# A change to a kernel

A Trainium2 kernel in Tile for eight cores. Each change is traced through the code before it is run; then its result is given, and at the end why.

## The inputs

From the reference program:

~~~python
D_MODEL = 1024
BATCH = 1
SEQ = 1024
DEPTH = 1
HEAD_DIM = 64
W_FOX = (D_MODEL * 3 // 8) // HEAD_DIM * HEAD_DIM
N_HEADS_FOX = W_FOX // HEAD_DIM
CONV_CH = D_MODEL // 4
W_DIL = D_MODEL - W_FOX - CONV_CH
N_HEADS_DIL = W_DIL // HEAD_DIM
DILATION_PAIRS = ((128, 1), (512, 4), (2048, 16))
CONV_K = 31
FFN_CONV_K = 3
D_FF = ((8 * D_MODEL // 3 + 127) // 128) * 128
Q_BLOCK = 128
EPS = 1e-6
OFF_QA = 0
OFF_KA = OFF_QA + W_FOX
OFF_VA = OFF_KA + W_FOX
OFF_FA = OFF_VA + W_FOX
OFF_QB = OFF_FA + N_HEADS_FOX
OFF_KB = OFF_QB + W_DIL
OFF_VB = OFF_KB + W_DIL
OFF_GV = OFF_VB + W_DIL
OFF_GG = OFF_GV + CONV_CH
N_IN = OFF_GG + CONV_CH
kernel_name = 'hybrid_fox_dilated_conformer_convffn'
_first_inputs = setup_float32
_narrow_inputs = setup_float32
~~~

The reference program's inputs, by name, type and shape, before any split over the cores:

~~~text
x: bfloat16 [1, 1024, 1024]
ln1_g: bfloat16 [1, 1024]
w_in: bfloat16 [1, 1024, 2822]
b_forget: bfloat16 [1, 6]
g_out_fox: bfloat16 [1, 384]
g_out_dil: bfloat16 [1, 384]
conv_w: bfloat16 [1, 31, 256]
conv_b: bfloat16 [1, 256]
cnorm_g: bfloat16 [1, 256]
cnorm_b: bfloat16 [1, 256]
w_o: bfloat16 [1, 1024, 1024]
ln2_g: bfloat16 [1, 1024]
w_up: bfloat16 [1, 1024, 5632]
ffn_conv_w: bfloat16 [1, 3, 5632]
ffn_conv_b: bfloat16 [1, 5632]
w_down: bfloat16 [1, 2816, 1024]
g_final: bfloat16 [1024]
~~~

## The kernel

This version passes the check below.

~~~python
from contextlib import ExitStack
import numpy as np
import ml_dtypes
import concourse.bass as bass
from concourse import mybir
from concourse.libnrt import PhysicalAddress
from concourse.replica_groups import get_dma_mask_from_physical, logical_to_physical_core_id
bf = mybir.dt.bfloat16
f32 = mybir.dt.float32
f16 = mybir.dt.float16
A = mybir.AluOpType
F = mybir.ActivationFunctionType
EPS = 1e-6
NEG = -60000.0
NF = 22
def input_shard_spec():
    return {}
def _count(delta):
    c = ((delta >= 0) & (delta <= 128)).astype(np.int64)
    c += (delta >= 0) & (delta <= 512) & (delta % 4 == 0)
    c += (delta >= 0) & (delta <= 2048) & (delta % 16 == 0)
    return c
SLOTS = [[0, 3, 4, 7], [1, 2, 5, 6]]
def _tables():
    p = np.arange(128)
    bft = ml_dtypes.bfloat16
    ma = np.zeros((2, 128, 1024), np.float32)
    mb = np.zeros((4, 128, 2560), np.float32)
    def mask(dil, delta):
        c = _count(delta) if dil else (delta >= 0).astype(np.int64)
        return np.where(c > 0, np.log(np.maximum(c, 1)), NEG)
    for dil in range(2):
        ma[dil] = mask(dil, p[:, None] - (np.arange(1024)[None] - 896))
        for par in range(2):
            o = 0
            for j in range(4):
                n = 256 * (j + 1)
                q = SLOTS[par][j] * 128 + p
                mb[dil * 2 + par][:, o:o + n] = mask(dil, q[:, None] - np.arange(n)[None])
                o += n
    eye = np.eye(128, dtype=np.float32)
    ids = np.zeros((2, 128, 256), np.float32)
    ids[0, :, 0:128] = eye
    ids[1, :, 128:256] = eye
    flags = np.zeros((8, 128, 8), np.float32)
    for r in range(8):
        flags[r, :, 0] = 1 - r % 2
        flags[r, :, 1] = r % 2
        flags[r, :, 2] = 1.0 if r < 4 else 0.0
        flags[r, :, 3] = 0.0 if r == 0 else 1.0
        flags[r, :, 4] = EPS
        flags[r, :, 5] = -0.5
        flags[r, :, 6] = 1.0
    hsel = np.zeros((16, 52), np.float32)
    for r in range(8):
        for t in range(2):
            for r2 in range(8):
                hsel[2 * r + t, 2 * r2 + t] = r // 4 == r2 // 4
    for i in range(2):
        for t in range(2):
            for c, r in ((0, 0), (1, 1), (2, 3)):
                hsel[2 * (4 * i + r) + t, 16 + 2 * (3 * i + c) + t] = 1
            for c, rs in ((0, (0, 1)), (2, (2, 3))):
                for r in rs:
                    hsel[2 * (4 * i + r) + t, 28 + 2 * (3 * i + c) + t] = 1
            hsel[2 * (4 * i + 2) + t, 40 + 2 * (3 * i + 1) + t] = 1
    return dict(
        hsel=hsel.astype(bft),
        ma=ma.astype(np.float16), mb=mb.astype(np.float16), ids=ids.astype(bft), flags=flags,
        eye=eye.astype(bft),
        tri=np.triu(np.ones((128, 128), np.float32)).astype(bft),
        gone=np.ones((128, 128), np.float32),
    )
def kernel(tc, ins, outs):
    nc = tc.nc
    x = ins["x"][0]
    w_in = ins["w_in"][0]
    T = _tables()
    D = {k: nc.inline_tensor(v, name="tb_" + k) for k, v in T.items()}
    pid = nc.sync.partition_id()
    snap = nc.sync.snap
    dil = snap(pid // 4)
    par = snap(pid % 2)
    r4 = snap(pid % 4)
    ha = snap(r4 + (r4 + 2) // 3)
    hb = snap((r4 // 2) * 4 + 1)
    GR = [list(range(8))]
    SYNC = mybir.DependencyInfo(mybir.DependencyClass.Sync, mybir.DependencyReason.DATA)
    def tie(a, b):
        tc.add_manual_dep(a.ins, b.ins.name, SYNC)
    persist = tc.sbuf_pool(name="persist", bufs=1, side="left")
    with persist as pp, tc.sbuf_pool(name="big", bufs=1, side="right", reuse_waits="tile") as pb:
        wo = pp.tile([128, 8, 1024], bf, name="wo")
        wup = pp.tile([128, 8, 5632], bf, name="wup")
        eye = pp.tile([128, 128], bf, name="eye")
        ones = pp.tile([128, 128], bf, name="ones")
        flg = pp.tile([128, 8], f32, name="flg")
        gone = pp.tile([128, 128], f32, name="gone")
        dum2 = pp.tile([128, 1], f32, name="dum2")
        mhalf = pp.tile([128, 1], f32, name="mhalf")
        vec1 = pp.tile([128, 90], f32, name="vec1")
        vech = pp.tile([128, 4], f32, name="vech")
        vec2 = pp.tile([128, 176], f32, name="vec2")
        xw = pp.tile([128, 8, 160], bf, name="xw")
        yT = pp.tile([128, 8, 130], bf, name="yT")
        xp = pp.tile([128, 8, 130], f32, name="xp")
        src = pp.tile([128, 9, 128], bf, name="src")
        yt = pp.tile([128, 8, 128], bf, name="yt")
        yh = pp.tile([16, 128], bf, name="yh")
        hsel = pp.tile([16, 52], bf, name="hsel")
        hg = pp.tile([16, 16], f32, name="hg")
        s0, s1, nfox, hfl = (flg[:, i:i + 1] for i in range(4))
        one1 = pp.tile([128, 1], f32, name="one1")
        onec = one1[:, 0:1]
        CW, G1, G2, GO, CB, NG, NB = 0, 62, 70, 78, 84, 86, 88
        def rstd(out, sums, n, np_=128):
            nc.vector.tensor_scalar(out=out, in0=sums, scalar1=1.0 / n, scalar2=EPS, op0=A.mult, op1=A.add)
            w = out.shape[-1]
            nc.gpsimd.tensor_tensor(out=out, in0=out, in1=mhalf[0:np_, :].to_broadcast([np_, w]), op=A.pow)
        def col_sums(col, chunks, parts):
            for i, (c0, w) in enumerate(parts):
                for k, c in enumerate(chunks):
                    nc.tensor.matmul(col[0:w, i:i + 1], lhsT=c[:, c0:c0 + w], rhs=ones[:, 0:1], start=(k == 0), stop=(k == len(chunks) - 1))
        def col_rstd(pool, col, parts, n, tag):
            rs = [pool.tile([w, 1], f32, name=f"{tag}r{i}") for i, (c0, w) in enumerate(parts)]
            for i, (c0, w) in enumerate(parts):
                rstd(rs[i][:], col[0:w, i:i + 1], n, w)
            return rs
        def diags(pool, rs, parts, name, **kw):
            ds = [pool.tile([w, w], f32, name=f"{name}d{i}", **kw) for i, (c0, w) in enumerate(parts)]
            for i, (c0, w) in enumerate(parts):
                nc.vector.tensor_scalar(out=ds[i][:], in0=eye[0:w, 0:w], scalar1=rs[i][:, 0:1], scalar2=None, op0=A.mult)
            return ds
        def spread(out, ds, parts):
            for i, (c0, w) in enumerate(parts):
                nc.tensor.matmul(out[:, c0:c0 + w], lhsT=gone[0:w, :], rhs=ds[i][:], start=True, stop=True)
        def rstd_rows(pool, out, col, chunks, parts, n, tag):
            col_sums(col, chunks, parts)
            spread(out, diags(pool, col_rstd(pool, col, parts, n, tag), parts, tag), parts)
        right = ExitStack()
        with (
            tc.sbuf_pool(name="ph1", bufs=1, side="left") as p1,
            tc.psum_pool(name="ps1", bufs=1) as ps,
        ):
            st1 = p1.tile([90, 128], bf, name="st1")
            st2 = p1.tile([88, 2, 128], bf, name="st2")
            wc = p1.tile([128, 8, 512], bf, name="wc")
            ma = p1.tile([128, 1024], f16, name="ma")
            mb = p1.tile([128, 2560], f16, name="mb")
            ids = p1.tile([128, 256], bf, name="ids")
            tri = p1.tile([128, 128], bf, name="tri")
            bfor = p1.tile([128, 2], bf, name="bfor")
            qk = p1.tile([128, 8, 256], bf, name="qk")
            dgp = tc.sbuf_pool(name="dgp", bufs=1, side="right")
            dg = right.enter_context(dgp).tile([128, 62, 128], bf, name="dg")
            pjs = ExitStack()
            pj_pool = pjs.enter_context(tc.sbuf_pool(name="proj", bufs=1, side="right"))
            wall = pj_pool.tile([128, 8, 386], bf, name="wall")
            xT = pb.tile([128, 8, 8, 128], bf, name="xT", tag="big")
            dma = nc.sync.dma_start
            act_dma = nc.scalar.dma_start
            def xload(t):
                nc.sync.dma_start_transpose(out=xT[:, t, :, :], in_=x[t * 128:(t + 1) * 128, :])
            act_dma(out=st1[G1:G1 + 8, :], in_=ins["ln1_g"][0].rearrange("(k p) -> k p", p=128))
            act_dma(out=eye[:], in_=D["eye"][:, :])
            w3 = w_in.rearrange("(k p) c -> p k c", p=128)
            xload(0)
            with nc.allow_non_contiguous_dma(reason="forget gate columns"):
                for j in range(3):
                    for hi, h in enumerate((ha, hb)):
                        off = snap(dil * 1158 + h * 64 + j * 384)
                        dma(out=wall[:, :, j * 128 + hi * 64:j * 128 + hi * 64 + 64], in_=w3[:, :, bass.ds(off, 64)])
                for hi, h in enumerate((ha, hb)):
                    dma(out=wall[:, :, 384 + hi:385 + hi], in_=w3[:, :, bass.ds(snap(h + 1152), 1)])
                for t in range(1, 4):
                    xload(t)
                for hi, h in enumerate((ha, hb)):
                    dma(out=bfor[:, hi:hi + 1], in_=ins["b_forget"][:, bass.ds(h, 1)].to_broadcast([128, 1]))
            act_dma(out=st1[CW:CW + 62, :], in_=ins["conv_w"][0].rearrange("k (c p) -> (k c) p", p=128))
            act_dma(out=st1[G2:G2 + 8, :], in_=ins["ln2_g"][0].rearrange("(k p) -> k p", p=128))
            act_dma(out=st1[GO:GO + 3, :], in_=ins["g_out_fox"][0].rearrange("(k p) -> k p", p=128))
            act_dma(out=st1[GO + 3:GO + 6, :], in_=ins["g_out_dil"][0].rearrange("(k p) -> k p", p=128))
            act_dma(out=st1[CB:CB + 2, :], in_=ins["conv_b"][0].rearrange("(k p) -> k p", p=128))
            act_dma(out=st1[NG:NG + 2, :], in_=ins["cnorm_g"][0].rearrange("(k p) -> k p", p=128))
            act_dma(out=st1[NB:NB + 2, :], in_=ins["cnorm_b"][0].rearrange("(k p) -> k p", p=128))
            dma(out=flg[:], in_=D["flags"][bass.ds(pid, 1), :, :].rearrange("o p f -> (o p) f"))
            wcl = lambda k: dma(out=wc[:, k:k + 2, :], in_=w3[:, k:k + 2, 2310:2822])
            xload(4)
            nc.sync.dma_start_transpose(out=xw[:, :, 32:160], in_=x[bass.ds(snap(pid * 128), 128), :])
            hal = snap((pid * 128 + 7 * 32 * 4 + 96) % 1024)
            nc.sync.dma_start_transpose(out=xw[:, :, 0:32], in_=x[bass.ds(hal, 32), :])
            xload(5)
            xload(6)
            xload(7)
            dma(out=tri[:], in_=D["tri"][:, :])
            dma(out=gone[:], in_=D["gone"][:, :])
            dma(out=ids[:], in_=D["ids"][bass.ds(par, 1), :, :].rearrange("o p f -> (o p) f"))
            for k in range(0, 8, 2):
                wcl(k)
            loads = []
            def load(out, in_):
                d = dma(out=out, in_=in_)
                loads.append(d)
                if len(loads) > 3:
                    tie(d, loads[-4])
            dma(out=ma[:], in_=D["ma"][bass.ds(dil, 1), :, :].rearrange("o p f -> (o p) f"))
            i4 = snap(dil * 2 + par)
            dma(out=mb[:], in_=D["mb"][bass.ds(i4, 1), :, :].rearrange("o p f -> (o p) f"))
            dma(out=hsel[:], in_=D["hsel"][:, :])
            act_dma(out=st2[0:88, 0, :], in_=ins["ffn_conv_w"][0, 0:2].rearrange("k (c p) -> (k c) p", p=128))
            act_dma(out=st2[0:44, 1, :], in_=ins["ffn_conv_w"][0, 2].rearrange("(c p) -> c p", p=128))
            act_dma(out=st2[44:88, 1, :], in_=ins["ffn_conv_b"][0].rearrange("(c p) -> c p", p=128))
            for k in range(8):
                load(wo[:, k, :], ins["w_o"][0, k * 128:(k + 1) * 128, :])
            wu3 = ins["w_up"][0].rearrange("(k p) c -> p k c", p=128)
            def load_up(f):
                for gv in range(2):
                    for k in (0, 4):
                        c = gv * 2816 + f * 128
                        load(wup[:, k:k + 4, c:c + 256], wu3[:, k:k + 4, c:c + 256])
            def load_down(out, f):
                load(out, ins["w_down"][0, f * 128:(f + 2) * 128, :].rearrange("(j p) c -> p j c", p=128))
            for f in range(0, 4, 2):
                load_up(f)
            nc.vector.memset(ones[:], 1.0)
            nc.vector.memset(mhalf[:], -0.5)
            nc.vector.memset(one1[:], 1.0)
            nc.scalar.activation(out=dum2[:], in_=onec, func=F.Softplus)
            wz = qk[:, 0:2, :]
            nc.vector.memset(wz, 0.0)
            tp = ps.tile([128, 512], bf, name="tp_v", tag="mm")
            nc.tensor.transpose(tp[:, 0:90], st1[:], eye[0:90, 0:90])
            nc.vector.tensor_copy(out=vec1[:], in_=tp[:, 0:90])
            nc.vector.tensor_scalar(out=vech[:], in0=vec1[:, NG:NG + 4], scalar1=0.5, scalar2=None, op0=A.mult)
            warm = ps.tile([128, 512], f32, name="warm", tag="yo")
            for i in range(10):
                nc.tensor.matmul(warm[:], lhsT=qk[:, 0, 0:128], rhs=wz, start=True, stop=True)
            for k in range(8):
                g = vec1[:, G1 + k:G1 + k + 1]
                if k % 2 == 0:
                    nc.vector.tensor_scalar(out=wall[:, k, :], in0=wall[:, k, :], scalar1=g, scalar2=None, op0=A.mult)
                else:
                    nc.scalar.activation(out=wall[:, k, :], in_=wall[:, k, :], func=F.Copy, scale=g)
            Q = [p1.tile([128, 1024], bf, name="Qa"), p1.tile([128, 512], bf, name="Qb")]
            K = [p1.tile([128, 1024], bf, name="Ka"), p1.tile([128, 1024], bf, name="Kb")]
            V = p1.tile([128, 8, 2, 65], bf, name="V")
            for h in range(2):
                nc.gpsimd.memset(Q[h][64:128, :], 1.0)
                nc.gpsimd.memset(K[h][64:128, :], 0.0)
                nc.gpsimd.memset(V[:, :, h, 64:65], 1.0)
            nc.gpsimd.memset(src[:, 0, :], 0.0)
            z = p1.tile([128, 8, 2], f32, name="z")
            lf = p1.tile([128, 8, 2], f32, name="lf")
            rst = p1.tile([128, 8], f32, name="rst")
            ch = p1.tile([128, 8, 35], bf, name="ch")
            cr = p1.tile([128, 8, 2], f32, name="cr")
            nm = p1.tile([128, 12], f32, name="nm")
            nc.gpsimd.memset(ch[:], 0.0)
            ssq = ps.tile([128, 12], f32, name="ssq", tag="mm")
            def squares(t):
                sq = pj_pool.tile([128, 8, 128], bf, name="sq", tag="sq", bufs=2)
                nc.vector.tensor_tensor(out=sq[:], in0=xT[:, t], in1=xT[:, t], op=A.mult)
                for k in range(8):
                    nc.tensor.matmul(ssq[:, t:t + 1], lhsT=sq[:, k, :], rhs=ones[:, 0:1], start=(k == 0), stop=(k == 7))
                rstd(rst[:, t:t + 1], ssq[:, t:t + 1], 1024)
            def gates(t):
                o = ssq[:, 2 * t - 4:2 * t - 2]
                for k in range(8):
                    nc.tensor.matmul(o, lhsT=xT[:, t, k, :], rhs=wall[:, k, 384:386], start=(k == 0), stop=(k == 7))
                logit(t, o)
            def logit(t, o):
                nc.vector.scalar_tensor_tensor(out=z[:, t, :], in0=o, scalar=rst[:, t:t + 1], in1=bfor[:], op0=A.mult, op1=A.add)
            def project(t):
                n = 386 if t < 6 else 384
                pj = ps.tile([128, 1024], f32, name="pj", tag="st", bufs=2)
                for k in range(8):
                    nc.tensor.matmul(pj[:, 0:n], lhsT=xT[:, t, k, :], rhs=wall[:, k, 0:n], start=(k == 0), stop=(k == 7))
                r = rst[:, t:t + 1]
                nc.vector.tensor_scalar(out=qk[:, t, :], in0=pj[:, 0:256], scalar1=r, scalar2=None, op0=A.mult)
                if t < 6:
                    logit(t, pj[:, 384:386])
                nc.scalar.activation(out=V[:, t, :, 0:64], in_=pj[:, 256:384].rearrange("p (h d) -> p h d", h=2), func=F.Copy, scale=r)
            def diag(j, eng):
                w = vec1[:, CW + j:CW + j + 1]
                if eng == "act":
                    nc.scalar.activation(out=dg[:, j, :], in_=eye[:], func=F.Copy, scale=w)
                elif eng == "dve":
                    nc.vector.tensor_scalar(out=dg[:, j, :], in0=eye[:], scalar1=w, scalar2=None, op0=A.mult)
                else:
                    nc.gpsimd.tensor_scalar(out=dg[:, j, :], in0=eye[:], scalar1=w, scalar2=1.0, op0=A.mult, op1=A.mult)
            def forget():
                nc.scalar.activation(out=lf[:], in_=z[:], func=F.Softplus, scale=-1.0)
                nc.scalar.activation(out=dum2[:], in_=onec, func=F.Exp)
                lfh = p1.tile([128, 2, 8, 2], bf, name="lfh")
                nc.vector.tensor_copy(out=lfh[:, 0], in_=lf[:])
                nc.vector.tensor_tensor(out=lfh[:, 1], in0=lf[:], in1=lfh[:, 0], op=A.subtract)
                cs = ps.tile([128, 8, 2], f32, name="cs", tag="mm")
                for i in range(2):
                    nc.tensor.matmul(cs[:], lhsT=tri[:], rhs=lfh[:, i], start=(i == 0), stop=False)
                for s in range(1, 8):
                    for i in range(2):
                        nc.tensor.matmul(cs[:, s:8, :], lhsT=ones[:], rhs=lfh[:, i, 0:8 - s, :], start=False, stop=(s == 7 and i == 1))
                hi, mid, lw = (ch[:, :, i:i + 33:32] for i in range(3))
                nc.vector.tensor_scalar(out=hi, in0=cs[:], scalar1=nfox, scalar2=None, op0=A.mult)
                nc.vector.scalar_tensor_tensor(out=cr[:], in0=cs[:], scalar=nfox, in1=hi, op0=A.mult, op1=A.subtract)
                nc.vector.tensor_copy(out=mid, in_=cr[:])
                nc.vector.tensor_tensor(out=lw, in0=cr[:], in1=mid, op=A.subtract)
                for g in range(2):
                    row = ps.tile([35, 512], f32, name="row", tag="pt", bufs=2)
                    for t in range(4):
                        nc.tensor.matmul(row[:, t * 128:(t + 1) * 128], lhsT=ch[:, 4 * g + t, :], rhs=eye[:], start=True, stop=True)
                    for h in range(2):
                        o, i_ = K[h][64:67, g * 512:(g + 1) * 512], row[32 * h:32 * h + 3, :]
                        if g == 0:
                            nc.vector.tensor_copy(out=o, in_=i_)
                        else:
                            nc.scalar.copy(out=o, in_=i_)
            def heads(g):
                a, b = 4 * g, 4 * g + 4
                c0, c1 = a * 128, b * 128
                kt = ps.tile([128, 512], bf, name="kt", tag="pt", bufs=2)
                for t in range(a, b):
                    nc.tensor.transpose(kt[:, (t - a) * 128:(t - a + 1) * 128], qk[:, t, 128:256], eye[:])
                nc.vector.tensor_copy(out=K[0][0:64, c0:c1], in_=kt[0:64, :])
                nc.vector.tensor_copy(out=K[1][0:64, c0:c1], in_=kt[64:128, :])
                qt = ps.tile([64, 512], bf, name="qt", tag="pt", bufs=2)
                for t in range(a, b):
                    nc.tensor.transpose(qt[:, (t - a) * 128:(t - a + 1) * 128], qk[:, t, 0:64], eye[:])
                nc.scalar.activation(out=Q[0][0:64, c0:c1], in_=qt[:], func=F.Copy, scale=0.125)
            def shared_q(g):
                qs = ps.tile([64, 256], f32, name="qs", tag="pt", bufs=2)
                for j in range(2 * g, 2 * g + 2):
                    o = qs[:, (j - 2 * g) * 128:(j - 2 * g + 1) * 128]
                    nc.tensor.matmul(o, lhsT=qk[:, SLOTS[0][j], 64:128], rhs=ids[:, 0:128], start=True, stop=False)
                    nc.tensor.matmul(o, lhsT=qk[:, SLOTS[1][j], 64:128], rhs=ids[:, 128:256], start=False, stop=True)
                nc.scalar.activation(out=Q[1][0:64, 256 * g:256 * g + 256], in_=qs[:], func=F.Copy, scale=0.125)
            offs = [0, 256, 768, 1536]
            units = [(0, 0), (0, 1), (1, 0), (0, 2), (1, 1), (0, 3), (0, 7), (1, 3), (0, 6), (1, 2), (0, 5), (0, 4)]
            yos = {}
            class Unit:
                def __init__(self, i):
                    self.i = i
                    self.h, self.j = units[i]
                    self.n = (self.j + 1) * (128 if self.h == 0 else 256)
                def scores(self):
                    h, j, n = self.h, self.j, self.n
                    self.s = ps.tile([128, 1024], f32, name="s", tag="st", bufs=2)
                    for c in range(0, n, 512):
                        e = min(n, c + 512)
                        nc.tensor.matmul(self.s[:, c:e], lhsT=Q[h][:, j * 128:(j + 1) * 128], rhs=K[h][:, c:e], start=True, stop=True)
                def soft(self):
                    h, j, n = self.h, self.j, self.n
                    mask = ma[:, 896 - j * 128:1024] if h == 0 else mb[:, offs[j]:offs[j] + n]
                    m = nm[:, h * 8 + j:h * 8 + j + 1]
                    sm = p1.tile([128, 1024], f32, name="sm", tag="sm", bufs=2)
                    nc.vector.tensor_tensor_reduce(out=sm[:, 0:n], in0=self.s[:, 0:n], in1=mask, scale=-1.0, scalar=3e38,
                                                   op0=A.add, op1=A.min, accum_out=m)
                    self.P = p1.tile([128, 1024], bf, name="P", tag="P", bufs=2)
                    nc.scalar.activation(out=self.P[:, 0:n], in_=sm[:, 0:n], func=F.Exp, scale=-1.0, bias=m)
                def turn(self):
                    n = self.n
                    pt = ps.tile([128, 1024], bf, name="pt", tag="pt", bufs=2)
                    for kb in range(n // 128):
                        nc.tensor.transpose(pt[:, kb * 128:(kb + 1) * 128], self.P[:, kb * 128:(kb + 1) * 128], eye[:])
                    self.PT = p1.tile([128, 1024], bf, name="PT", tag="PT", bufs=2)
                    if self.i % 2:
                        nc.scalar.copy(out=self.PT[:, 0:n], in_=pt[:, 0:n])
                    else:
                        nc.vector.tensor_copy(out=self.PT[:, 0:n], in_=pt[:, 0:n])
                def values(self):
                    h, j, n = self.h, self.j, self.n
                    g = self.i // 6
                    if g not in yos:
                        yos[g] = ps.tile([128, 6, 65], f32, name="yo", tag="yo")
                    u = j - 4 * g if h == 0 else 4 + j - 2 * g
                    for kb in range(n // 128):
                        nc.tensor.matmul(yos[g][:, u, :], lhsT=self.PT[:, kb * 128:(kb + 1) * 128], rhs=V[:, kb, h, :], start=(kb == 0), stop=(kb == n // 128 - 1))
            def finish(g):
                yo = yos[g]
                rc = p1.tile([128, 10], f32, name="rc", tag="rc", bufs=2)
                nc.vector.reciprocal(out=rc[:, 0:6], in_=yo[:, :, 64])
                nc.vector.tensor_scalar(out=rc[:, 6:8], in0=rc[:, 4:6], scalar1=s0, scalar2=None, op0=A.mult)
                nc.vector.tensor_scalar(out=rc[:, 8:10], in0=rc[:, 4:6], scalar1=s1, scalar2=None, op0=A.mult)
                b0 = 1 + 4 * g
                nc.vector.tensor_tensor(out=src[:, b0:b0 + 4, 0:64], in0=yo[:, 0:4, 0:64],
                                        in1=rc[:, 0:4].unsqueeze(2).to_broadcast([128, 4, 64]), op=A.mult)
                nc.vector.tensor_tensor(out=src[:, b0:b0 + 4:3, 64:128], in0=yo[:, 4:6, 0:64],
                                        in1=rc[:, 6:8].unsqueeze(2).to_broadcast([128, 2, 64]), op=A.mult)
                nc.vector.tensor_tensor(out=src[:, b0 + 1:b0 + 3, 64:128], in0=yo[:, 4:6, 0:64],
                                        in1=rc[:, 8:10].unsqueeze(2).to_broadcast([128, 2, 64]), op=A.mult)
            ms = ExitStack()
            ms.enter_context(tc.manual_schedule(engines={mybir.EngineType.Pool}))
            dj = list(range(62))
            CVP = [(32, 128), (0, 32)]
            cv = {}
            squares(0)
            for t in range(8):
                if t < 5:
                    squares(t + 1)
                project(t)
                if t == 4:
                    squares(6)
                    squares(7)
                    gates(6)
                    gates(7)
                for eng in ("pool", "act", "pool", "act", "pool", "act", "pool", "pool" if t < 4 else "dve"):
                    if dj:
                        diag(dj.pop(0), eng)
                if t == 4:
                    nc.vector.tensor_scalar(out=xw[:, :, 0:32], in0=xw[:, :, 0:32], scalar1=hfl, scalar2=None, op0=A.mult)
                    sqw = p1.tile([128, 8, 160], bf, name="sqw", tag="sm", bufs=2)
                    nc.scalar.activation(out=sqw[:], in_=xw[:], func=F.Square)
                if t == 5:
                    forget()
                    sw = ps.tile([128, 164], f32, name="sw", tag="yo")
                    col_sums(sw[:, 160:162], [sqw[:, k, :] for k in range(8)], CVP)
                    cv["r"] = col_rstd(p1, sw[:, 160:162], CVP, 1024, "sw")
                if t == 6:
                    xg = p1.tile([128, 8, 160], bf, name="xg", tag="sm", bufs=2)
                    for k in range(8):
                        nc.vector.tensor_scalar(out=xg[:, k, :], in0=xw[:, k, :], scalar1=vec1[:, G1 + k:G1 + k + 1], scalar2=None, op0=A.mult)
                    rw = p1.tile([128, 160], f32, name="rw", tag="PT", bufs=2)
                    spread(sw, diags(p1, cv["r"], CVP, "sw", tag="P", bufs=2), CVP)
                    nc.vector.tensor_copy(out=rw[:], in_=sw[:, 0:160])
                if t == 3:
                    heads(0)
                    shared_q(0)
            pjs.close()
            wda = pb.tile([128, 8, 1024], bf, name="wda", tag="big")
            for f in range(4, NF, 2):
                load_up(f)
                if f <= 10:
                    load_down(wda[:, f - 4:f - 2, :], f - 4)
            q1 = right.enter_context(tc.sbuf_pool(name="ph1b", bufs=1, side="right", reuse_waits="tile"))
            cin = q1.tile([128, 2, 160], bf, name="cin")
            gvs = q1.tile([128, 2, 160], f32, name="gvs")
            ggs = q1.tile([128, 2, 160], f32, name="ggs")
            rwb = rw[:].unsqueeze(1).to_broadcast([128, 2, 160])
            yc = q1.tile([128, 2, 130], bf, name="yc")
            xc = q1.tile([128, 2, 130], f32, name="xc")
            xq = q1.tile([128, 2, 130], bf, name="xq")
            sg = q1.tile([128, 2, 130], f32, name="sg")
            pgs = {}
            def cv_proj(part):
                if not pgs:
                    pg = ps.tile([128, 1024], f32, name="pg", tag="st", bufs=2)
                    for i in range(2):
                        pgs[i] = pg[:, i * 512:i * 512 + 320].rearrange("p (c f) -> p c f", c=2)
                for c in range(2):
                    for k in range(8):
                        m = (part * 2 + c) * 128
                        nc.tensor.matmul(pgs[part][:, c, :], lhsT=wc[:, k, m:m + 128], rhs=xg[:, k, :], start=(k == 0), stop=(k == 7))
            def cv_gate():
                nc.vector.tensor_tensor(out=ggs[:], in0=pgs[1], in1=rwb, op=A.mult)
                nc.scalar.activation(out=ggs[:], in_=ggs[:], func=F.Tanh, scale=0.5)
            def cv_value():
                nc.vector.tensor_tensor(out=gvs[:], in0=pgs[0], in1=rwb, op=A.mult)
                nc.vector.scalar_tensor_tensor(out=cin[:], in0=ggs[:], scalar=1.0, in1=gvs[:], op0=A.add, op1=A.mult)
            pcs = {}
            def cv_taps(c, part):
                if part == 0:
                    pcs[c] = ps.tile([128, 130], f32, name="pc", tag="mm")
                pc = pcs[c]
                for k in range(part * 8, min(31, part * 8 + 8)):
                    nc.tensor.matmul(pc[:], lhsT=dg[:, 2 * k + c, :], rhs=cin[:, c, k:k + 130], start=(k == 0), stop=(k == 30))
            def cv_bias(c):
                nc.vector.tensor_scalar(out=yc[:, c, :], in0=pcs[c][:], scalar1=0.5, scalar2=vec1[:, CB + c:CB + c + 1], op0=A.mult, op1=A.add)
            nrm = {}
            def cv_sum():
                nrm["mu"] = ps.tile([128, 130], f32, name="mu", tag="mm")
                for c in range(2):
                    nc.tensor.matmul(nrm["mu"][:], lhsT=ones[:], rhs=yc[:, c, :], start=(c == 0), stop=(c == 1))
            def cv_center():
                for c in range(2):
                    nc.vector.scalar_tensor_tensor(out=xc[:, c, :], in0=nrm["mu"][:], scalar=-1.0 / 256, in1=yc[:, c, :], op0=A.mult, op1=A.add)
                nc.gpsimd.tensor_tensor(out=xq[:], in0=xc[:], in1=xc[:], op=A.mult)
            LNP = [(2, 128), (0, 2)]
            def cv_sq():
                nrm["v"] = ps.tile([128, 132], f32, name="va", tag="mm")
                col_sums(nrm["v"][:, 130:132], [xq[:, c, :] for c in range(2)], LNP)
            def cv_rstd():
                nrm["r"] = col_rstd(q1, nrm["v"][:, 130:132], LNP, 256, "va")
            def cv_spread():
                nrm["d"] = diags(q1, nrm["r"], LNP, "va")
            def cv_bcast():
                spread(nrm["v"], nrm["d"], LNP)
            def cv_scale():
                for c in range(2):
                    nc.vector.tensor_tensor(out=xc[:, c, :], in0=xc[:, c, :], in1=nrm["v"][:, 0:130], op=A.mult)
                    nc.gpsimd.tensor_scalar(out=xc[:, c, :], in0=xc[:, c, :], scalar1=vech[:, c:c + 1],
                                            scalar2=vech[:, 2 + c:3 + c], op0=A.mult, op1=A.add)
            def cv_out():
                nc.scalar.activation(out=sg[:], in_=xc[:], func=F.Tanh)
                nc.vector.scalar_tensor_tensor(out=yT[:, 6:8, :], in0=sg[:], scalar=1.0, in1=xc[:], op0=A.add, op1=A.mult)
            def ffn_vectors():
                for i in range(2):
                    if i == 0:
                        nc.vector.tensor_copy(out=hg[:], in_=hsel[:, 0:16])
                    tv = ps.tile([128, 88], bf, name="tv", tag="mm")
                    nc.tensor.transpose(tv[:], st2[:, i, :], eye[0:88, 0:88])
                    nc.vector.tensor_copy(out=vec2[:, i * 88:(i + 1) * 88], in_=tv[:])
            ms.close()
            ms = ExitStack()
            ms.enter_context(tc.manual_schedule(engines={mybir.EngineType.PE, mybir.EngineType.Activation, mybir.EngineType.DVE, mybir.EngineType.Pool}))
            us = [Unit(i) for i in range(12)]
            cv_proj(1)
            cv_proj(0)
            us[0].scores()
            us[0].soft()
            cv_gate()
            cv_value()
            heads(1)
            shared_q(1)
            us[1].scores()
            taps = lambda c, *parts: [lambda p=p: cv_taps(c, p) for p in parts]
            pe_steps = {0: taps(0, 0, 1), 1: taps(0, 2, 3), 2: taps(1, 0), 3: taps(1, 1), 4: taps(1, 2, 3), 5: [cv_sum], 6: [cv_sq], 8: [cv_bcast]}
            post = {2: [lambda: cv_bias(0)], 5: [lambda: cv_bias(1)], 6: [cv_center], 7: [cv_rstd, lambda: finish(0)], 8: [cv_spread], 9: [cv_scale], 10: [cv_out]}
            for i in range(12):
                if i + 2 < 12:
                    us[i + 2].scores()
                if i + 1 < 12:
                    us[i + 1].soft()
                for st in post.get(i, []):
                    st()
                us[i].turn()
                for st in pe_steps.get(i, []):
                    st()
                if i < 6:
                    k = i
                    nc.gpsimd.tensor_scalar(out=wo[:, k, :], in0=wo[:, k, :], scalar1=vec1[:, GO + k:GO + k + 1], scalar2=1.0,
                                            op0=A.mult, op1=A.mult)
                if i:
                    us[i - 1].values()
            us[11].values()
            finish(1)
            with tc.collective(replica_groups=GR, shared_outs=[yt[:], yh[:]], sems=1) as cc:
                (rv,) = cc.sems
                i1 = cc.remote_dma_broadcast_einops(yt[:], src[:, 1:9, :], remote_sem=rv, rearrange="R p S f -> S p R f")
                i2 = cc.remote_dma_broadcast_einops(yh[:], src[126:128, 0:8, :], remote_sem=rv, rearrange="R p S f -> S (R p) f")
                cc.wait_inc(rv, i1 + i2, acquire=[yt[:], yh[:]])
            ffn_vectors()
            for m0, n in ((0, 3), (3, 3), (6, 2)):
                px = ps.tile([128, 3, 130], f32, name="px", tag="pt", bufs=2)
                for m in range(m0, m0 + n):
                    for k in (6, 7):
                        nc.tensor.matmul(px[:, m - m0, :], lhsT=wo[:, k, m * 128:(m + 1) * 128], rhs=yT[:, k, :], start=(k == 6), stop=(k == 7))
                nc.vector.tensor_tensor(out=xp[:, m0:m0 + n, :], in0=px[:, 0:n, :], in1=xw[:, m0:m0 + n, 30:160], op=A.add)
            wm = ps.tile([128, 1024], f32, name="wm", tag="st", bufs=2)
            for i in range(6):
                nc.tensor.matmul(wm[:, 0:512], lhsT=src[:, 4, :], rhs=src[:, 1:5, :], start=True, stop=True)
            nc.scalar.activation(out=dum2[:], in_=onec, func=F.Silu)
            right.close()
        with (
            tc.sbuf_pool(name="wdp", bufs=1, side="right", reuse_waits="tile") as pw,
            tc.sbuf_pool(name="ph2", bufs=1, side="left", reuse_waits="tile") as p2,
            tc.psum_pool(name="ps2", bufs=1, reuse_waits="tile") as ps,
        ):
            wdn = [wda[:, 2 * i:2 * i + 2, :] for i in range(4)] + [pw.tile([128, 2, 1024], bf, name=f"wdn{i}")[:] for i in range(4, NF // 2)]
            for i in range(4, NF // 2):
                load_down(wdn[i], 2 * i)
            gfin = p2.tile([128, 1024], bf, name="gfin")
            nc.sync.dma_start(out=gfin[:], in_=ins["g_final"][:].unsqueeze(0).to_broadcast([128, 1024]))
            pts = [ps.tile([128, 3, 130], bf, name=f"pt{i}", tag="u", bufs=5) for i in range(2)]
            ss = p2.tile([128, 2], f32, name="ss")
            jq = p2.tile([128, 512], bf, name="jq")
            jr = p2.tile([128, 512], bf, name="jr")
            ys = p2.tile([128, 6, 128], bf, name="ys")
            ss16 = p2.tile([16, 1], f32, name="ss16")
            r16 = p2.tile([16, 1], f32, name="r16")
            j16 = p2.tile([16, 128], bf, name="j16")
            ys16 = p2.tile([16, 128], bf, name="ys16")
            hp = ps.tile([128, 16], f32, name="hp", tag="s2")
            v0 = yt[:, 0:4].rearrange("p g f -> p (g f)")
            v1 = yt[:, 4:8].rearrange("p g f -> p (g f)")
            nc.scalar.activation(out=jq[:], in_=v0, func=F.Square, accum_out=ss[:, 0:1])
            nc.vector.tensor_tensor_reduce(out=jr[:], in0=v1, in1=v1, scale=1.0, scalar=0.0,
                                           op0=A.mult, op1=A.add, accum_out=ss[:, 1:2])
            nc.scalar.activation(out=j16[:], in_=yh[:], func=F.Square, accum_out=ss16[:])
            rstd(ss[:], ss[:], 384)
            y4 = yt[:].rearrange("p (g e) f -> p g e f", g=2)
            nc.vector.tensor_tensor(out=y4[:, :, 0:4:3, 64:128], in0=y4[:, :, 0:4:3, 64:128], in1=y4[:, :, 1:3, 64:128], op=A.add)
            nc.tensor.matmul(hp[0:16, 12:13], lhsT=hg[:], rhs=ss16[:], start=True, stop=True)
            rstd(r16[:], hp[0:16, 12:13], 384, 16)
            for i in range(2):
                nc.vector.tensor_scalar(out=ys[:, 3 * i:3 * i + 3:2, :], in0=yt[:, 4 * i:4 * i + 4:3, :], scalar1=ss[:, i:i + 1], scalar2=None, op0=A.mult)
                nc.scalar.activation(out=ys[:, 3 * i + 1, :].rearrange("p (e f) -> p e f", e=2), in_=yt[:, 4 * i + 1:4 * i + 3, 0:64],
                                     func=F.Copy, scale=ss[:, i:i + 1])
            nc.vector.tensor_scalar(out=ys16[:], in0=yh[:], scalar1=r16[:, 0:1], scalar2=None, op0=A.mult)
            for c in (0, 2, 1, 3, 5, 4):
                nc.tensor.transpose(pts[c // 3][:, c % 3, 2:130], ys[:, c, :], eye[:])
            nc.tensor.matmul(hp[0:64, 0:12], lhsT=ys16[:, 0:64], rhs=hsel[:, 16:28], start=True, stop=True)
            nc.tensor.matmul(hp[64:128, 0:12], lhsT=ys16[:, 64:128], rhs=hsel[:, 28:40], start=True, stop=False)
            nc.tensor.matmul(hp[64:128, 0:12], lhsT=ys16[:, 0:64], rhs=hsel[:, 40:52], start=False, stop=True)
            nc.vector.tensor_copy(out=yT[:, 0:3, 2:130], in_=pts[0][:, :, 2:130])
            nc.scalar.copy(out=yT[:, 3:6, 2:130], in_=pts[1][:, :, 2:130])
            nc.vector.tensor_copy(out=yT[:, 0:6, 0:2], in_=hp[:, 0:12].rearrange("p (c t) -> p c t", t=2))
            x2 = p2.tile([128, 8, 130], bf, name="x2")
            x2g = p2.tile([128, 8, 130], bf, name="x2g")
            x2s = p2.tile([128, 8, 130], bf, name="x2s")
            h2 = p2.tile([128, 8, 130], bf, name="h2")
            groups = [(0, 3), (3, 3), (6, 2)]
            pos = [ps.tile([128, 3, 130], f32, name=f"po{m0}", tag="u", bufs=5) for m0, n in groups]
            for gi, (m0, n) in enumerate(groups):
                po = pos[gi]
                for m in range(m0, m0 + n):
                    for i, k in enumerate([0, 2, 1, 3, 5, 4]):
                        nc.tensor.matmul(po[:, m - m0, :], lhsT=wo[:, k, m * 128:(m + 1) * 128], rhs=yT[:, k, :], start=(i == 0), stop=(i == 5))
                nc.vector.tensor_tensor(out=x2[:, m0:m0 + n, :], in0=po[:, 0:n, :], in1=xp[:, m0:m0 + n, :], op=A.add)
                nc.scalar.activation(out=x2s[:, m0:m0 + n, :], in_=x2[:, m0:m0 + n, :], func=F.Square)
                for m in range(m0, m0 + n):
                    nc.vector.tensor_scalar(out=x2g[:, m, :], in0=x2[:, m, :], scalar1=vec1[:, G2 + m:G2 + m + 1], scalar2=None, op0=A.mult)
            ms.close()
            hid = p2.tile([128, NF, 128], bf, name="hid")
            dn = [ps.tile([128, 512], f32, name=f"dn{i}") for i in range(2)]
            def down(f):
                for i in range(2):
                    nc.tensor.matmul(dn[i][:], lhsT=hid[:, f, :], rhs=wdn[f // 2][:, f % 2, i * 512:(i + 1) * 512], start=(f == 0), stop=(f == NF - 1))
                if f == 0:
                    for m in range(8):
                        nc.tensor.matmul(dn[m // 4][:, (m % 4) * 128:(m % 4 + 1) * 128], lhsT=x2[:, m, 2:130], rhs=eye[:], start=False, stop=False)
            LATE = 4
            COPY = 10
            def up(f):
                pu = [ps.tile([128, 130], f32, name=f"pu{i}", tag="u", bufs=5)[:] for i in range(2)]
                for i in range(2):
                    for k in range(8):
                        c = i * 2816 + f * 128
                        nc.tensor.matmul(pu[i], lhsT=wup[:, k, c:c + 128], rhs=(x2g if f < LATE else h2)[:, k, :], start=(k == 0), stop=(k == 7))
                if f < COPY:
                    ur = p2.tile([128, 2, 130], bf, name="ur", tag="ur", bufs=6)
                    for i in range(2):
                        nc.scalar.copy(out=ur[:, i, :], in_=pu[i])
                    pu = [ur[:, i, :] for i in range(2)]
                    return pu, ur
                return pu, None
            def finish_feature(f, pu, ur):
                u = pu
                if f < LATE:
                    u = p2.tile([128, 2, 130], bf, name="uu", tag="uu", bufs=2)
                    (nc.vector if f == 0 else nc.gpsimd).tensor_tensor(out=u[:], in0=ur[:], in1=r2[:].unsqueeze(1).to_broadcast([128, 2, 130]), op=A.mult)
                    u = [u[:, i, :] for i in range(2)]
                ac = p2.tile([128, 2, 128], f32, name="ac", tag="ac", bufs=4)
                for i in range(2):
                    j = i * 22 + f
                    if LATE <= f < COPY and i:
                        nc.gpsimd.tensor_scalar(out=ac[:, i, :], in0=u[i][:, 0:128], scalar1=vec2[:, j:j + 1], scalar2=vec2[:, 132 + j:133 + j],
                                                op0=A.mult, op1=A.add)
                    else:
                        nc.scalar.activation(out=ac[:, i, :], in_=u[i][:, 0:128], func=F.Identity,
                                             scale=vec2[:, j:j + 1], bias=vec2[:, 132 + j:133 + j])
                    for tap in (1, 2):
                        nc.vector.scalar_tensor_tensor(out=ac[:, i, :], in0=u[i][:, tap:tap + 128], scalar=vec2[:, tap * 44 + j:tap * 44 + j + 1],
                                                       in1=ac[:, i, :], op0=A.mult, op1=A.add)
                sl = p2.tile([128, 128], f32, name="sl", tag="sl", bufs=3)
                nc.scalar.activation(out=sl[:], in_=ac[:, 0, :], func=F.Silu)
                eng = nc.gpsimd if f < NF - 1 else nc.vector
                eng.tensor_tensor(out=hid[:, f, :], in0=sl[:], in1=ac[:, 1, :], op=A.mult)
            s2 = ps.tile([128, 132], f32, name="s2", tag="s2")
            r2 = p2.tile([128, 130], bf, name="r2")
            S2P = [(2, 128), (0, 2)]
            col_sums(s2[:, 130:132], [x2s[:, k, :] for k in range(8)], S2P)
            rs2 = col_rstd(p2, s2[:, 130:132], S2P, 1024, "s2")
            pend = [up(f) for f in range(LATE - 1)]
            spread(s2, diags(p2, rs2, S2P, "s2"), S2P)
            nc.vector.tensor_copy(out=r2[:], in_=s2[:, 0:130])
            nc.vector.tensor_scalar(out=r2[:, 0:2], in0=r2[:, 0:2], scalar1=hfl, scalar2=None, op0=A.mult)
            for i in range(2):
                nc.vector.tensor_tensor(out=h2[:, 4 * i:4 * i + 4, :], in0=x2g[:, 4 * i:4 * i + 4, :],
                                        in1=r2[:].unsqueeze(1).to_broadcast([128, 4, 130]), op=A.mult)
            fin = {4: -1, 5: 0, 6: 1, 7: 2, 8: 3, 9: 4, 10: 6, 11: 8, 12: 10}
            done = dwn = 0
            for f in range(LATE - 1, NF):
                pend.append(up(f))
                while done <= fin.get(f, f if f > 12 else -1):
                    finish_feature(done, *pend[done])
                    done += 1
                while dwn < min(done - 1, max(f - 5, 0)) or (f == NF - 1 and dwn < NF):
                    down(dwn)
                    dwn += 1
            fs = p2.tile([128, 4], f32, name="fs")
            jf = p2.tile([128, 2, 512], bf, name="jf")
            ob = p2.tile([128, 2, 512], bf, name="ob")
            og = p2.tile([128, 512], f32, name="og")
            ag = wo[:].rearrange("p r (i f) -> p r i f", i=4)
            ob4 = ob[:].rearrange("p i (j f) -> p (i j) f", j=2)
            nc.scalar.activation(out=jf[:, 0, :], in_=dn[0][:], func=F.Square, accum_out=fs[:, 0:1])
            with tc.manual_schedule(engines={mybir.EngineType.Activation, mybir.EngineType.DVE, mybir.EngineType.Pool}):
                nc.scalar.activation(out=jf[:, 1, :], in_=dn[1][:], func=F.Square, accum_out=fs[:, 1:2])
                nc.vector.tensor_scalar(out=fs[:, 2:3], in0=fs[:, 0:1], scalar1=1.0 / 1024, scalar2=EPS, op0=A.mult, op1=A.add)
                nc.vector.tensor_tensor(out=og[:, 0:256], in0=dn[0][:, 0:256], in1=gfin[:, 0:256], op=A.mult)
                nc.vector.scalar_tensor_tensor(out=fs[:, 3:4], in0=fs[:, 1:2], scalar=1.0 / 1024, in1=fs[:, 2:3], op0=A.mult, op1=A.add)
                nc.gpsimd.tensor_tensor(out=fs[:, 3:4], in0=fs[:, 3:4], in1=mhalf[:], op=A.pow)
                nc.vector.tensor_tensor(out=og[:, 256:512], in0=dn[0][:, 256:512], in1=gfin[:, 256:512], op=A.mult)
                for i in range(2):
                    nc.vector.tensor_scalar(out=ob4[:, i, :], in0=og[:, i * 256:(i + 1) * 256], scalar1=fs[:, 3:4], scalar2=None, op0=A.mult)
                for i in range(2, 4):
                    nc.vector.scalar_tensor_tensor(out=ob4[:, i, :], in0=dn[1][:, (i - 2) * 256:(i - 1) * 256], scalar=fs[:, 3:4],
                                                   in1=gfin[:, i * 256:(i + 1) * 256], op0=A.mult, op1=A.mult)
            with tc.collective(replica_groups=GR, shared_outs=[wo[:]], sems=4) as cc:
                for arm in tc.SwitchCoreId([mybir.EngineType.Pool], n=256):
                    rank = arm.logical % 8
                    core = [logical_to_physical_core_id(arm.logical - rank + q, arm.node_id_4, trn_type="TRN2") for q in range(8)]
                    masks = [get_dma_mask_from_physical(core[q], core[0]) for q in range(1, 8)]
                    if rank:
                        dst = PhysicalAddress.from_phys(core[0])
                        for i in range(4):
                            cc.remote_dma(ag[:, rank, i, :], ob4[:, i, :], remote_sem=cc.sems[i], pid=dst.pnc, routing_id=dst.rid,
                                          dma_engine_mask=masks[rank - 1])
                    else:
                        cc.wait_entry_barrier(synchronizes=[wo[:]])
                        for i in range(4):
                            cc.wait_inc(cc.sems[i], sum(bin(m).count("1") for m in masks), acquire=[ag[:, :, i, :]])
            out3 = outs[0][0].rearrange("(r p) f -> p r f", p=128)
            for i in range(2):
                nc.scalar.dma_start(out=out3[:, 0, i * 512:(i + 1) * 512], in_=ob[:, i, :])
            for i in range(4):
                for r0, r1 in ((1, 4), (4, 8)):
                    nc.sync.dma_start(out=out3[:, r0:r1, i * 256:(i + 1) * 256], in_=ag[:, r0:r1, i, :])
~~~

## The check

Each version is built for the chip and then run in the instruction-level simulator with its race detector on. The run must end, and the outputs must be finite and agree with the reference within bounds. A version can fail by a data race, a semaphore race, a deadlock, NaN or inf, wrong values, a read of memory that it has not written, or a refusal by the build. The simulator fills memory that was never written with NaN and refuses most reads of bytes that still belong to an earlier tile. Tile gives a tile its slot at its first write; tiles of one tag take their slots in the order in which the code first writes them, while other ready work may be reordered; a deadlock over slots is found when the kernel is built. The race detector takes semaphore waits and drains, with what follows from them, as order. Queue order serves between TensorE's matmuls and transposes, except in the row-tile case below; on another engine it does not order a compute instruction's write after an earlier compute instruction's read, whatever the distance. It also counts as data races, when nothing orders them, two engines on one PSUM bank and 32-partition quadrant, reads included; two matmuls from different row tiles of one tiling mode into one bank and quadrant; and two Pool instructions in which different Q7 cores both read or both write the same 16 partitions, the cores being counted from each operand's start partition. A wait on an engine's compute instruction covers its earlier compute instructions. Most reads of SBUF or PSUM bytes last written under another tensor's name are refused, padding included.

## Change 1, to the kernel above

~~~diff
--- before.py
+++ after.py
@@ -225,7 +225,7 @@
             nc.vector.memset(ones[:], 1.0)
             nc.vector.memset(mhalf[:], -0.5)
             nc.vector.memset(one1[:], 1.0)
-            nc.scalar.activation(out=dum2[:], in_=onec, func=F.Softplus)
+            table = nc.scalar.activation(out=dum2[:], in_=onec, func=F.Softplus)
             wz = qk[:, 0:2, :]
             nc.vector.memset(wz, 0.0)
             tp = ps.tile([128, 512], bf, name="tp_v", tag="mm")
@@ -240,7 +240,10 @@
                 if k % 2 == 0:
                     nc.vector.tensor_scalar(out=wall[:, k, :], in0=wall[:, k, :], scalar1=g, scalar2=None, op0=A.mult)
                 else:
-                    nc.scalar.activation(out=wall[:, k, :], in_=wall[:, k, :], func=F.Copy, scale=g)
+                    fold = nc.scalar.activation(out=wall[:, k, :], in_=wall[:, k, :], func=F.Copy, scale=g)
+                    if table is not None:
+                        tie(fold, table)
+                        table = None
             Q = [p1.tile([128, 1024], bf, name="Qa"), p1.tile([128, 512], bf, name="Qb")]
             K = [p1.tile([128, 1024], bf, name="Ka"), p1.tile([128, 1024], bf, name="Kb")]
             V = p1.tile([128, 8, 2, 65], bf, name="V")
@@ -257,17 +260,23 @@
             nm = p1.tile([128, 12], f32, name="nm")
             nc.gpsimd.memset(ch[:], 0.0)
             ssq = ps.tile([128, 12], f32, name="ssq", tag="mm")
-            def squares(t):
+            def sumsq(t):
                 sq = pj_pool.tile([128, 8, 128], bf, name="sq", tag="sq", bufs=2)
                 nc.vector.tensor_tensor(out=sq[:], in0=xT[:, t], in1=xT[:, t], op=A.mult)
                 for k in range(8):
                     nc.tensor.matmul(ssq[:, t:t + 1], lhsT=sq[:, k, :], rhs=ones[:, 0:1], start=(k == 0), stop=(k == 7))
+            def squares(t):
+                sumsq(t)
                 rstd(rst[:, t:t + 1], ssq[:, t:t + 1], 1024)
-            def gates(t):
-                o = ssq[:, 2 * t - 4:2 * t - 2]
-                for k in range(8):
-                    nc.tensor.matmul(o, lhsT=xT[:, t, k, :], rhs=wall[:, k, 384:386], start=(k == 0), stop=(k == 7))
-                logit(t, o)
+            def squares_and_gates():
+                for t in (6, 7):
+                    sumsq(t)
+                for t in (6, 7):
+                    for k in range(8):
+                        nc.tensor.matmul(ssq[:, 2 * t - 4:2 * t - 2], lhsT=xT[:, t, k, :], rhs=wall[:, k, 384:386], start=(k == 0), stop=(k == 7))
+                rstd(rst[:, 6:8], ssq[:, 6:8], 1024)
+                for t in (6, 7):
+                    logit(t, ssq[:, 2 * t - 4:2 * t - 2])
             def logit(t, o):
                 nc.vector.scalar_tensor_tensor(out=z[:, t, :], in0=o, scalar=rst[:, t:t + 1], in1=bfor[:], op0=A.mult, op1=A.add)
             def project(t):
@@ -290,7 +299,7 @@
                     nc.gpsimd.tensor_scalar(out=dg[:, j, :], in0=eye[:], scalar1=w, scalar2=1.0, op0=A.mult, op1=A.mult)
             def forget():
                 nc.scalar.activation(out=lf[:], in_=z[:], func=F.Softplus, scale=-1.0)
-                nc.scalar.activation(out=dum2[:], in_=onec, func=F.Exp)
+                nc.scalar.activation(out=dum2[:], in_=lf[:, 0, 0:1], func=F.Exp)
                 lfh = p1.tile([128, 2, 8, 2], bf, name="lfh")
                 nc.vector.tensor_copy(out=lfh[:, 0], in_=lf[:])
                 nc.vector.tensor_tensor(out=lfh[:, 1], in0=lf[:], in1=lfh[:, 0], op=A.subtract)
@@ -399,32 +408,29 @@
                     squares(t + 1)
                 project(t)
                 if t == 4:
-                    squares(6)
-                    squares(7)
-                    gates(6)
-                    gates(7)
+                    squares_and_gates()
                 for eng in ("pool", "act", "pool", "act", "pool", "act", "pool", "pool" if t < 4 else "dve"):
                     if dj:
                         diag(dj.pop(0), eng)
-                if t == 4:
+                if t == 3:
+                    heads(0)
+                    shared_q(0)
+                if t == 3:
                     nc.vector.tensor_scalar(out=xw[:, :, 0:32], in0=xw[:, :, 0:32], scalar1=hfl, scalar2=None, op0=A.mult)
                     sqw = p1.tile([128, 8, 160], bf, name="sqw", tag="sm", bufs=2)
                     nc.scalar.activation(out=sqw[:], in_=xw[:], func=F.Square)
-                if t == 5:
-                    forget()
                     sw = ps.tile([128, 164], f32, name="sw", tag="yo")
                     col_sums(sw[:, 160:162], [sqw[:, k, :] for k in range(8)], CVP)
                     cv["r"] = col_rstd(p1, sw[:, 160:162], CVP, 1024, "sw")
+                if t == 4:
+                    forget()
+                    rw = p1.tile([128, 160], f32, name="rw", tag="PT", bufs=2)
+                    spread(sw, diags(p1, cv["r"], CVP, "sw", tag="P", bufs=2), CVP)
+                    nc.vector.tensor_copy(out=rw[:], in_=sw[:, 0:160])
                 if t == 6:
                     xg = p1.tile([128, 8, 160], bf, name="xg", tag="sm", bufs=2)
                     for k in range(8):
                         nc.vector.tensor_scalar(out=xg[:, k, :], in0=xw[:, k, :], scalar1=vec1[:, G1 + k:G1 + k + 1], scalar2=None, op0=A.mult)
-                    rw = p1.tile([128, 160], f32, name="rw", tag="PT", bufs=2)
-                    spread(sw, diags(p1, cv["r"], CVP, "sw", tag="P", bufs=2), CVP)
-                    nc.vector.tensor_copy(out=rw[:], in_=sw[:, 0:160])
-                if t == 3:
-                    heads(0)
-                    shared_q(0)
             pjs.close()
             wda = pb.tile([128, 8, 1024], bf, name="wda", tag="big")
             for f in range(4, NF, 2):
~~~

### Trace

1. Hunks in order. (a) The Softplus activation on `dum2` is kept as `table`. (b) The first odd-`k` fold of `wall` is tied to `table`. (c) `squares` splits into `sumsq` plus `rstd`; `gates` becomes `squares_and_gates`, touching `ssq` columns 6:12 (tag "mm"), `rst[:, 6:8]` and `z[:, 6:8]`. (d) The Exp table primer reads `lf[:, 0, 0:1]` instead of `onec`. (e) The loop over `t` is rearranged: `heads(0)`/`shared_q(0)` now come ahead of the halo work at t = 3; `xw` scaling, `sqw` (tag "sm"), `sw` (tag "yo") and `cv["r"]` move to t = 3; `forget()` moves from t = 5 to t = 4; `rw` (tag "PT"), the diagonals (tag "P") and `spread` move from t = 6 to t = 4; `xg` stays at t = 6.

2. Hunks (a) and (b). `tie(fold, table)` calls `add_manual_dep(fold.ins, table.ins.name, SYNC)`, the same form in which `load` makes the newer `d` depend on `loads[-4]`. Can it form a cycle? `table` reads only `onec`, written by a memset, and writes `dum2`; nothing it needs comes from `wall`. At k = 1 the tie is made and `table` becomes None, so k = 3, 5, 7 skip it. The edge points backwards in program order and closes without a cycle.

3. Hunk (c), indices. For t = 6, `2 * t - 4:2 * t - 2` is 8:10; for t = 7 it is 10:12. The tile is `[128, 12]`, so both fit, and the sums go to columns 6 and 7. Does one group's `start=True` harm another? The order is: column 6 with k = 0..7, column 7 with k = 0..7, columns 8:10, then 10:12. Each group ends before the next begins. The Trainium skill's PSUM page says that the first matmul of a group clears has-written bits over the bank and quadrants, not data, so finished columns keep their sums. These groups stay intact.

4. Hunk (c), the batched `rstd`. Here `out` is `rst[:, 6:8]`, width 2, and `mhalf[0:128, :].to_broadcast([128, 2])` matches. VectorE reads PSUM into SBUF; GpSimd then sees only `rst` and `mhalf`, both in SBUF, so the rule that GpSimd cannot touch PSUM holds. `logit` runs after `rstd` and reads `rst[:, 6]` and `rst[:, 7]`, just written. Tile tracks these accesses, so VectorE waits for the last matmul in the bank and for the Pool power.

5. Hunk (d). `lf[:, 0, 0:1]` is `[128, 1]` f32, written by the Softplus one line above under the same name. The operand is legal; its contents depend on `z`, taken up in step 7.

6. Hunk (e), halo part at t = 3. `xw` and `flg` are loaded by DMAs issued before the loop, and Tile orders the reads behind them. `sqw` takes one "sm" slot and `sw` follows `warm` in "yo"; `warm` has no later access. `col_rstd` puts its power instructions on Pool, which runs in program order under `manual_schedule`; they need `sqw`, which needs `xw`, and neither needs a later Pool instruction. No cycle shows. At t = 4 the two diagonals use the two "P" slots, `rw` the first "PT" slot; `spread` writes `sw[:, 0:160]` while the sums sit in columns 160:162, already consumed by `col_rstd`. Nothing fails there.

7. Hunk (e), `forget()` at t = 4. It begins `nc.scalar.activation(out=lf[:], in_=z[:], func=F.Softplus, scale=-1.0)`, a read of all `[128, 8, 2]` of `z`. Which instructions have written each slot by then?
 - t = 0: `project(0)` takes `if t < 6: logit(t, pj[:, 384:386])` and writes `z[:, 0, :]`.
 - t = 1, 2, 3: likewise `z[:, 1]`, `z[:, 2]`, `z[:, 3]`.
 - t = 4: `squares(5)` writes `rst[:, 5]` only; `project(4)` writes `z[:, 4]`; `squares_and_gates()` writes `z[:, 6]` and `z[:, 7]`; then `forget()` reads `z[:]`.
 - t = 5: `project(5)` writes `z[:, 5, :]`, after that read in program order.
 The suspicion is that slot 5 is missing at the read.

8. Testing it: could another line write `z[:, 5, :]` earlier? The only writer of `z` is `logit`, called from `project` for t = 0..5 and from `squares_and_gates` for 6 and 7. There is no memset of `z`; the Pool memsets cover `Q`, `K`, `V`, `src` and `ch`. Could scheduling put `project(5)` first? Tile records dependencies in traced order, so the `logit` of t = 5 is a write after the read of `z[:]` and must follow it. The read therefore precedes the write on every schedule. Before the change, `forget()` stood at t = 5 after `project(5)`, and all eight slots were filled.

9. What the bytes hold. `z` is its own tile in `p1`, a one-buffer pool opened right after `persist` on the left side, and no earlier tile is seen to occupy those bytes. They were never written, so the simulator has them as NaN. The Softplus therefore reads 128 × 2 unwritten f32 values in slot 5. From there `lf[:, 5]` is spoiled, `lfh` copies it, and the matmuls into `cs` carry it into block 5 and the later blocks, then into `ch` and rows 64:67 of `K`. On a fox core this reaches the scores. On a dilated core `nfox` is 0, but 0 times NaN is still NaN.

10. Tag "mm" for the moved `cs`: its slot frees after the `logit` of t = 7, which is traced before `forget()`; `cs` is not stuck. The `row` tiles use "pt" after `heads(0)` and `shared_q(0)` have read theirs, so no slot deadlock appears.

11. Weighing. The tie, the batched gates and the moved halo work close. The early `forget()` reads `z[:, 5, :]` before its only writer, certainly and on every schedule, and the build has no evident reason to refuse it. The forecast is a read of never-written memory at that Softplus; its visible form may be a NaN report, but the unwritten read comes first.

Verdict before the run: it reads memory that it has not written, or goes out of bounds (chance of passing: 2 in 100).

### Result

The version read memory that it had not written, or went out of bounds.

~~~text
concourse.bass_interp.WorkerFailure: Worker process crashed during simulation: 1 (exit code 1), 2 (exit code 1), 3 (exit code 1), 4 (exit code 1), 5 (exit code 1), 6 (exit code 1), 7 (exit code 1), 8 (exit code 1)
Worker 1 raised RuntimeError: Attempt to read data for sbuf tensor z_245 (id: 43) accessed memory that's partially uninitialized
(The other workers' errors are in this exception's `raised`, and on stderr.)
~~~

## Trying a fix

Steps 7 to 9 found this fault: the message's `z_245` is the tile `z`, and the partially uninitialized part is `z[:, 5, :]`, read by the Softplus in `forget()` at t = 4. The repair tried here puts that read after `project(5)`; only the call moves.

~~~diff
--- before.py
+++ after.py
@@ -423,6 +423,7 @@
                     col_sums(sw[:, 160:162], [sqw[:, k, :] for k in range(8)], CVP)
                     cv["r"] = col_rstd(p1, sw[:, 160:162], CVP, 1024, "sw")
+                if t == 5:
+                    forget()
                 if t == 4:
-                    forget()
                     rw = p1.tile([128, 160], f32, name="rw", tag="PT", bufs=2)
                     spread(sw, diags(p1, cv["r"], CVP, "sw", tag="P", bufs=2), CVP)
~~~

By the end of `project(5)` all eight slots of `z` have a writer, so the Softplus reads only written bytes. The batched gates, the tie, the primer on `lf` and the early `sw` and `rw` stay. No tile is added, and `cs` still follows `ssq` in tag "mm" after its last reader. The remaining risk is a race in the moved halo work that the crash hid; the recount shows none. Chance of passing: 88 in 100.

The patched version passed the check.

The run confirms that, with `forget()` back at t = 5, the check passes; the patched version was not run on a chip. The patch gives up one part of the change, the earlier `forget()`. Writing slot 5 ahead of the call would be another place to mend. The tie, the primer, the batched gates and the moved halo work passed together; no run tested one alone.

## Why change 1 failed

A read that is traced before its only writer stays before it on every schedule, because Tile records the later write as a write after a read. Before the change, the place of `forget()` after `project(5)` protected these lines: it was the last of the calls that fill `z`, and nothing else initializes the tile.

A chip would be harmed too (not run): by the code, the Softplus would take stale bytes for block 5's gates, and the running sums carry them into blocks 5 to 7. On a dilated core `nfox` multiplies those sums by 0, so only an inf or a NaN among them would do harm there.

The trace in hindsight. The forecast was right. Step 7 decided it by listing the writers of `z` trip by trip, and step 8 closed the escape by finding `logit` to be the only writer.

The result settles step 9's doubt that earlier bytes might lie there, and step 11's whether a NaN report would come first: the read was refused. Step 10 is borne out as well: a deadlock over slots is found when the kernel is built, and this version was built and reached the simulator. The pass of the patched version agrees with step 11 that the tie, the batched gates and the moved halo work close.

To carry over. When a whole-tile read such as `in_=z[:]` is moved to an earlier loop trip, list the trip that writes each slot and check that all of them precede the new place.
